# A change to a kernel

A Trainium2 kernel in Tile for eight cores. Each change is traced through the code before it is run; then its result is given, and at the end why.

## The inputs

From the reference program:

~~~python
D_MODEL = 1024
BATCH = 1
SEQ = 512
DEPTH = 1
D_A = 1024
CONV_A = 3
D_B = 1024
CONV_B = 31
D_C = 1024
N_HEADS_C = 8
HEAD_C = D_C // N_HEADS_C
CHUNK = 128
N_BRANCH = 3
SPLITS = (D_A, 2 * D_A, 3 * D_A, 3 * D_A + D_B, 3 * D_A + 2 * D_B, 3 * D_A + 2 * D_B + 2 * D_C)
D_IN = 3 * D_A + 2 * D_B + 2 * D_C + N_BRANCH * D_MODEL
N_GROUPS_MOE = 4
EXPERTS_PER_GROUP = 8
N_EXPERTS = N_GROUPS_MOE * EXPERTS_PER_GROUP
TOP_K = 2
D_FF_EXPERT = 512
MOE_BLOCK = 128
RMS_EPS = 1e-6
LN_EPS = 1e-5
kernel_name = "hybrid_conv_gmlp_hmoe_encoder"
_drawn_inputs = setup_float32
def setup_float32(seed: int = 0) -> dict:
    key = jax.random.key(0)
    ks = jax.random.split(key, 26)
    def nrm(k, shape, scale):
        return jax.random.normal(k, shape, jnp.float32) * scale
    def gain(k, shape):
        return 1.0 + 0.02 * jax.random.normal(k, shape, jnp.float32)
    L, D = DEPTH, D_MODEL
    return {
        "x": nrm(ks[0], (BATCH, SEQ, D), 1.0),
        "norm_mix": gain(ks[1], (L, D)),
        "w_in": nrm(ks[2], (L, D, D_IN), D ** -0.5),
        "conv_a": nrm(ks[3], (L, CONV_A, D_A), CONV_A ** -0.5),
        "w_a_out": nrm(ks[4], (L, D_A, D), D_A ** -0.5),
        "conv_b": nrm(ks[5], (L, CONV_B, D_B), CONV_B ** -0.5),
        "ln_b_g": gain(ks[6], (L, D_B)),
        "ln_b_b": nrm(ks[7], (L, D_B), 0.02),
        "w_b_out": nrm(ks[8], (L, D_B, D), D_B ** -0.5),
        "ln_c_g": gain(ks[9], (L, D_C)),
        "ln_c_b": nrm(ks[10], (L, D_C), 0.02),
        "w_s": nrm(ks[11], (L, N_HEADS_C, CHUNK, CHUNK), CHUNK ** -0.5),
        "b_s": gain(ks[12], (L, N_HEADS_C, CHUNK)),
        "w_c_out": nrm(ks[13], (L, D_C, D), D_C ** -0.5),
        "w_o": nrm(ks[14], (L, D, D), D ** -0.5),
        "norm_ffn": gain(ks[15], (L, D)),
        "w_group": nrm(ks[16], (L, D, N_GROUPS_MOE), D ** -0.5),
        "b_group": nrm(ks[17], (L, N_GROUPS_MOE), 0.01),
        "w_router": nrm(ks[18], (L, D, N_EXPERTS), D ** -0.5),
        "b_router": nrm(ks[19], (L, N_EXPERTS), 0.01),
        "w1": nrm(ks[20], (L, N_EXPERTS, D, D_FF_EXPERT), D ** -0.5),
        "w3": nrm(ks[21], (L, N_EXPERTS, D, D_FF_EXPERT), D ** -0.5),
        "w2": nrm(ks[22], (L, N_EXPERTS, D_FF_EXPERT, D), D_FF_EXPERT ** -0.5),
        "norm_final": gain(ks[23], (D,)),
    }
def setup_float32(seed=0):
    import zlib
    import numpy as np
    out = dict(_drawn_inputs(seed))
    spreads = {}
    factors = {'ln_b_g': 14.351,
     'ln_b_b': 16.005,
     'ln_c_g': 17.052,
     'ln_c_b': 17.515,
     'b_s': 16.673,
     'b_group': 23.65,
     'b_router': 19.996,
     'norm_final': 8.436,
     'norm_ffn': 4.401}
    for name, (base, spread) in spreads.items():
        noise = np.random.default_rng([zlib.crc32(name.encode()), seed]).standard_normal(out[name].shape)
        drawn = base * np.exp(spread * noise) if base else spread * noise
        out[name] = __import__('jax').numpy.asarray(drawn.astype(out[name].dtype))
    for name, factor in factors.items():
        out[name] = (out[name] * factor).astype(out[name].dtype)
    return out
def setup_inputs():
    return {k: jnp.asarray(v).astype(jnp.bfloat16) for k, v in setup_float32(0).items()}
~~~

## The kernel

This version passes the check below.

~~~python
import concourse.bass as bass
import concourse.tile as tile
from concourse import mybir
DT = mybir.dt
F32, F32R, BF16, F16, U32, I32 = DT.float32, DT.float32r, DT.bfloat16, DT.float16, DT.uint32, DT.int32
AF = mybir.ActivationFunctionType
ALU = mybir.AluOpType
AX = mybir.AxisListType
PSUM = bass.MemoryType.PSUM
GROUPS = [list(range(8))]
D = 1024
T = 512
FF = 512
NCH = 4
CORES = ("core_a", "core_b", "hbm")
def input_shard_spec():
    return {
        "conv_a": (None, None, CORES),
        "conv_b": (None, None, CORES),
        "w_a_out": (None, None, CORES),
        "w_b_out": (None, None, CORES),
        "w_c_out": (None, None, CORES),
        "w_o": (None, None, CORES),
        "ln_b_g": (None, CORES),
        "ln_b_b": (None, CORES),
        "ln_c_g": (None, CORES),
        "ln_c_b": (None, CORES),
        "w_s": (None, CORES, None, None),
        "b_s": (None, CORES, None),
        "w_group": (None, CORES, None),
        "w_router": (None, CORES, None),
    }
def kernel(tc, ins, outs):
    nc = tc.nc
    out = outs[0]
    pools = []
    def pool(**kw):
        p = tc.tile_pool(**kw)
        pools.append(p)
        return p.__enter__()
    const = pool(name="const", bufs=1)
    scr = pool(name="scr", bufs=1)
    ps = pool(name="ps", bufs=7, space=PSUM)
    psf = pool(name="psf", bufs=1, space=PSUM)
    dram = pool(name="dram", bufs=1, space=bass.MemoryType.DRAM)
    KB = 1024
    OFS = dict(ZC=0, ZA=8, ZB=16, hT=24, diag=40, LG=132, Y0=0, Y1=4, OF0=16, OF1=64, X2s=8, MT0=124, MT1=128, X2=140,
               xe=32, ye0=20, ye1=22, ye2=68, ye3=70, w1_3=40, w3_3=48, w2_3=56, zero=73,
               xt=84, junk0=92, junk1=94, rsd=96, onesf=98, hident=98.5, fill=99)
    for g in range(3):
        for i, n in enumerate(("w1", "w3", "w2")):
            OFS[f"{n}_{g}"] = 76 + 24 * g + 8 * i
    OFS["w2_2"] = 24
    ORDER = ["val", "gate", "v", "u", "xa", "ca", "ba", "ga", "gc", "gb"]
    for i, n in enumerate(ORDER):
        OFS["w_" + n] = 55.5 + 4 * (i % 5)
        OFS["raw_" + n] = 100 + 2 * i
    WOF = dict(vraw=16.5, RSB=0, RSB2=2, v=4, vn=6, u=8, val=10, sg=12, zp=14, gt=4, zc=10, zt=12, xa=6, tp=16.5, t0=20.75,
               zn=18.75, sh=4, th=8, t_ga=22.75, t_gc=24.75, t_gb=26.75, macc=14, tmp=16.5, tmp2=18.75, x2T=10, S=18.75,
               sa0=0, sa1=2, ac0=4, ac1=5, yc_in=28.75, ya_in=29.75, yb_in=30.75, m16_0=6, m16_1=6.5, x2b=7, of0=12, of1=12.5, og0=0, og1=1, acc=28.75, prod0=20.75, prod1=22.75, prod2=24.75, prod3=26.75, pair=14, iota=8, islot=9, x2q=16.5, xer=22.75)
    wk = pool(name="wk", bufs=1)
    def wt(shape, dtype, name):
        return wk.tile(shape, dtype, name=name, offset=int(WOF[name] * KB))
    ov = pool(name="ov", bufs=1)
    def big(shape, dtype, name):
        return ov.tile(shape, dtype, name=name, offset=int(OFS[name] * KB))
    def bank(shape, dtype=F32):
        return ps.tile(shape, dtype, tag="bank", name="bank")
    pid = nc.sync.partition_id()
    pid_v = nc.vector.partition_id()
    ctx = nc.allow_non_contiguous_dma(reason="weight column slices")
    ctx.__enter__()
    sched = tc.manual_schedule()
    sched.__enter__()
    xt = big([128, NCH, D], BF16, "xt")
    xin = ins["x"][0].rearrange("(c p) d -> p c d", p=128)
    w_in = ins["w_in"][0].rearrange("(k p) n -> p k n", p=128)
    BL = dict(xa=0, ba=1, ca=2, val=3, gate=4, u=5, v=6, ga=7, gb=8, gc=9)
    wraw, wr = {}, {}
    def load_x(c):
        nc.sync.dma_start(out=xt[:, c, :], in_=xin[:, c, :])
    def load_w(nme):
        w = big([128, 8, 128], BF16, "raw_" + nme)
        nc.sync.dma_start(out=w[:], in_=w_in[:, :, bass.ds(pid * 128 + BL[nme] * 1024, 128)])
        wraw[nme] = w
    def conv_w(nme, eng=None):
        r = big([128, 8, 128], F32R, "w_" + nme)
        if eng is None:
            nc.gpsimd.tensor_copy(out=r[:], in_=wraw[nme][:])
        else:
            nc.scalar.activation(out=r[:], in_=wraw[nme][:], func=AF.Copy)
        wr[nme] = r
    g8 = const.tile([8, 128], BF16, name="g8")
    rows = const.tile([46, 128], BF16, name="rows")
    nc.sync.dma_start(out=g8[:], in_=ins["norm_mix"][0].rearrange("(k p) -> k p", p=128))
    load_x(0)
    load_x(1)
    load_x(2)
    load_x(3)
    load_w("val")
    nc.sync.dma_start(out=rows[0:31, :], in_=ins["conv_b"][0])
    load_w("gate")
    load_w("v")
    wsb = const.tile([128, 128], BF16, name="wsb")
    bs_row = const.tile([1, 128], BF16, name="bs_row")
    identf = const.tile([128, 128], F32, name="identf")
    nc.gpsimd.memset(identf[:], 1.0)
    nc.gpsimd.affine_select(out=identf[:], in_=identf[:], pattern=[[-1, 128]], compare_op=ALU.is_equal,
                            fill=0.0, base=0, channel_multiplier=1)
    nhalf = const.tile([128, NCH], F32, name="nhalf")
    nc.vector.memset(nhalf[:], -0.5)
    warm = const.tile([128, 1], F32, name="warm")
    nc.scalar.activation(out=warm[:], in_=nhalf[:, 0:1], func=AF.Gelu_apprx_tanh)
    identb = const.tile([128, 128], BF16, name="identb")
    nc.vector.tensor_copy(out=identb[:], in_=identf[:])
    onesb = const.tile([128, 128], BF16, name="onesb")
    nc.gpsimd.memset(onesb[:], 1.0)
    onesf = big([128, 128], F32, "onesf")
    nc.gpsimd.memset(onesf[:], 1.0)
    ident2 = const.tile([128, 128], BF16, name="ident2")
    nc.vector.tensor_scalar_mul(out=ident2[:], in0=identf[:], scalar1=2.0)
    hident = big([128, 128], F32, "hident")
    nc.vector.tensor_scalar_mul(out=hident[:], in0=identf[:], scalar1=0.5)
    def inv_sqrt(dst, src):
        nc.gpsimd.tensor_tensor(out=dst, in0=src, in1=nhalf[:, 0:src.shape[1]], op=ALU.pow)
    for lo_, n, src in (
        (31, 3, ins["conv_a"][0]),
        (34, 1, ins["ln_c_g"][:, :]),
        (35, 1, ins["ln_c_b"][:, :]),
        (36, 1, ins["ln_b_g"][:, :]),
        (37, 1, ins["ln_b_b"][:, :]),
        (38, 8, ins["norm_ffn"][0].rearrange("(k p) -> k p", p=128)),
    ):
        nc.gpsimd.dma_start(out=rows[lo_:lo_ + n, :], in_=src)
    pfill = psf.tile([128, T], F32, name="pfill")
    ofill = big([128, T], BF16, "fill")
    nc.vector.memset(ofill[:], 1.0)
    def fill(n, src=None):
        src = ofill[:] if src is None else src
        for _ in range(n):
            nc.tensor.matmul(pfill[:, 0:src.shape[1]], lhsT=src[:, 0:128], rhs=src, start=True, stop=True)
    zp = wt([128, T + 32], F32R, "zp")
    nc.gpsimd.memset(zp[:, 0:16].bitcast(F32), 0.0)
    nc.gpsimd.memset(zp[:, 16 + T:].bitcast(F32), 0.0)
    AGP = "R p f -> S p R f"
    lc_sa = const.tile([128, 8, 2 * NCH], F32, name="lc_sa")
    lb_sa = const.tile([128, 8, 2 * NCH], F32, name="lb_sa")
    ZC = big([128, 8, T], F16, "ZC")
    ZA = big([128, 8, T], F16, "ZA")
    ZB = big([128, 8, T], F16, "ZB")
    MT = [big([128, 8, 256], F16, f"MT{h}") for h in range(2)]
    LG = big([128, 8, NCH, 37], F32, "LG")
    X2 = big([128, 8, NCH, 128], BF16, "X2")
    block = tc.collective(replica_groups=GROUPS, sems=9,
                          shared_outs=[t[:] for t in (lc_sa, lb_sa, ZC, ZA, ZB, *MT, LG, X2)])
    cc = block.__enter__()
    s0, sl, sc, sa_, sb, *sm_, r0, r1 = cc.sems
    def gather_channels(dst, src, sem):
        return cc.remote_dma_broadcast_einops(dst[:], src[:], remote_sem=sem, repeat="R (a k) f -> S (R a) k f",
                                              sizes={"k": 8})
    ss = const.tile([128, NCH], F32, name="ss")
    rs = const.tile([128, NCH], F32, name="rs")
    gmix = const.tile([128, 8], F32, name="gmix")
    cv = const.tile([128, 46], F32, name="cv")
    p = bank([128, 8], BF16)
    nc.tensor.transpose(p[:], g8[:], identb[0:8, 0:8])
    nc.vector.tensor_copy(out=gmix[:], in_=p[:])
    fill(2)
    hT = big([128, 8, T], F32R, "hT")
    p_val = bank([128, T])
    pxt = {}
    def x_transpose(c):
        if c == 3:
            ts = [bank([128, 4, 128], BF16) for i in range(2)]
        else:
            t = bank([128, 8, 128], BF16)
            ts = [t[:, 0:4], t[:, 4:8]]
        for k in range(8):
            nc.tensor.transpose(ts[k // 4][:, k % 4, :], xt[:, c, k * 128:(k + 1) * 128], identb[:])
        pxt[c] = ts if c == 3 else t
    def x_square(c):
        junk = big([128, D], BF16, f"junk{c % 2}")
        nc.scalar.activation(out=junk[:], in_=xt[:, c, :], func=AF.Square, accum_out=ss[:, c:c + 1])
    def x_chunk(c):
        cs = slice(c * 128, (c + 1) * 128)
        if c == 3:
            nc.vector.tensor_mul(out=hT[:, 0:4, cs], in0=pxt[c][0][:],
                                 in1=gmix[:, 0:4].unsqueeze(2).to_broadcast((128, 4, 128)))
            for k in range(4, 8):
                nc.scalar.activation(out=hT[:, k, cs], in_=pxt[c][1][:, k - 4, :], func=AF.Copy, scale=gmix[:, k:k + 1])
        else:
            nc.vector.tensor_mul(out=hT[:, :, cs], in0=pxt[c][:], in1=gmix[:].unsqueeze(2).to_broadcast((128, 8, 128)))
    def half(nme, p, h):
        for k in range(8):
            nc.tensor.matmul(p[:, h * 256:(h + 1) * 256], lhsT=wr[nme][:, k, :], rhs=hT[:, k, h * 256:(h + 1) * 256],
                             start=k == 0, stop=k == 7)
    x_transpose(0)
    x_transpose(1)
    x_square(0)
    x_chunk(0)
    x_square(1)
    x_chunk(1)
    x_transpose(2)
    x_transpose(3)
    fill(2)
    p_cv = bank([128, 46], BF16)
    nc.tensor.transpose(p_cv[:], rows[:], identb[0:46, 0:46])
    fill(2)
    x_square(2)
    x_chunk(2)
    x_square(3)
    conv_w("val")
    nc.scalar.activation(out=cv[:], in_=p_cv[:], func=AF.Copy)
    x_chunk(3)
    nc.gpsimd.tensor_scalar(out=rs[:], in0=ss[:], scalar1=1.0 / D, scalar2=1e-6, op0=ALU.mult, op1=ALU.add)
    inv_sqrt(rs[:], rs[:])
    half("val", p_val, 0)
    half("val", p_val, 1)
    conv_w("gate")
    xs = const.tile([128, NCH, 128], BF16, name="xs")
    def proj(nme, ks=range(8), p=None):
        p = bank([128, T]) if p is None else p
        for k in ks:
            nc.tensor.matmul(p[:], lhsT=wr[nme][:, k, :], rhs=hT[:, k, :], start=k == 0, stop=k == 7)
        return p
    def allgather(dst, src, pat):
        with tc.collective(replica_groups=GROUPS, shared_outs=[dst], sems=1) as cc:
            (recv,) = cc.sems
            inc = cc.remote_dma_broadcast_einops(dst, src, remote_sem=recv, repeat=pat)
            cc.wait_inc(recv, inc, acquire=[dst])
    def ln_finish(sa, nme):
        sm = const.tile([128, 2 * NCH], F32, name=nme + "_sm")
        nc.vector.tensor_reduce(out=sm[:], in_=sa[:].rearrange("p r f -> p f r"), axis=AX.X, op=ALU.add)
        m2 = const.tile([128, NCH], F32, name=nme + "_m2")
        nc.vector.scalar_tensor_tensor(out=m2[:], in0=sm[:, 0:NCH], scalar=1.0 / D / D, in1=sm[:, 0:NCH],
                                       op0=ALU.mult, op1=ALU.mult)
        rstd = const.tile([128, NCH], F32, name=nme + "_rstd")
        nc.vector.scalar_tensor_tensor(out=rstd[:], in0=sm[:, NCH:], scalar=1.0 / D, in1=m2[:], op0=ALU.mult,
                                       op1=ALU.subtract)
        nc.vector.tensor_scalar(out=rstd[:], in0=rstd[:], scalar1=0.0, scalar2=1e-5, op0=ALU.max, op1=ALU.add)
        inv_sqrt(rstd[:], rstd[:])
        mv = const.tile([128, NCH], F32, name=nme + "_mv")
        nc.vector.tensor_scalar_mul(out=mv[:], in0=sm[:, 0:NCH], scalar1=1.0 / D)
        return mv, rstd
    def sumsq(dst, src):
        sq = scr.tile([128, 128], F32, name="sq", tag="sq")
        nc.vector.scalar_tensor_tensor(out=sq[:], in0=src, scalar=1.0, in1=src, op0=ALU.mult, op1=ALU.mult,
                                       accum_out=dst)
    diag = big([128, 31, 128], F32R, "diag")
    NPE = 25
    todo = list(range(NPE))
    def diags(n, eng):
        for _ in range(min(n, len(todo))):
            k = todo.pop(0)
            if eng is nc.vector:
                nc.vector.tensor_scalar_mul(out=diag[:, k, :], in0=hident[:], scalar1=cb[:, k:k + 1])
            else:
                nc.scalar.activation(out=diag[:, k, :], in_=hident[:], func=AF.Copy, scale=cb[:, k:k + 1])
    load_w("u")
    nc.sync.dma_start(out=wsb[:], in_=ins["w_s"][0, 0])
    nc.sync.dma_start(out=bs_row[:], in_=ins["b_s"][0])
    for nme in ("xa", "ca", "ba", "ga", "gc", "gb"):
        load_w(nme)
    conv_w("v")
    rsd = big([128, NCH, 128], F32, "rsd")
    nc.vector.tensor_mul(out=rsd[:], in0=identf[:].unsqueeze(1).to_broadcast((128, NCH, 128)),
                         in1=rs[:].unsqueeze(2).to_broadcast((128, NCH, 128)))
    nc.vector.tensor_copy(out=xs[:], in_=xt[:, :, bass.ds(pid_v * 128, 128)])
    p_rs = bank([128, T])
    nc.tensor.matmul(p_rs[:], lhsT=onesf[:], rhs=rsd[:].rearrange("p c f -> p (c f)"), start=True, stop=True)
    cb, ca_w, gffn = cv[:, 0:31], cv[:, 31:34], cv[:, 38:46]
    lcg, lcb, lbg, lbb = (cv[:, i:i + 1] for i in (34, 35, 36, 37))
    diags(3, nc.vector)
    diags(4, nc.scalar)
    RSB = wt([128, T], F32, "RSB")
    nc.scalar.activation(out=RSB[:], in_=p_rs[:], func=AF.Copy)
    conv_w("u")
    conv_w("xa")
    diags(4, nc.vector)
    val = wt([128, T], F32, "val")
    nc.vector.tensor_mul(out=val[:], in0=p_val[:], in1=RSB[:])
    diags(5, nc.scalar)
    p = proj("gate")
    diags(1, nc.vector)
    sg = wt([128, T], F32, "sg")
    nc.vector.tensor_mul(out=sg[:], in0=p[:], in1=RSB[:])
    nc.scalar.activation(out=sg[:], in_=sg[:], func=AF.Tanh, scale=0.5)
    diags(2, nc.vector)
    nc.vector.scalar_tensor_tensor(out=zp[:, 16:16 + T], in0=sg[:], scalar=1.0, in1=val[:], op0=ALU.add, op1=ALU.mult)
    diags(3, nc.scalar)
    p = proj("v")
    diags(1, nc.vector)
    vraw = wt([128, T], F32, "vraw")
    nc.vector.tensor_mul(out=vraw[:], in0=p[:], in1=RSB[:])
    nc.scalar.activation(out=vraw[:], in_=vraw[:], func=AF.Gelu_apprx_tanh)
    diags(5, nc.vector)
    diags(5, nc.scalar)
    conv_w("ca")
    conv_w("ba")
    conv_w("ga")
    cbh = const.tile([128, 31 - NPE], F32, name="cbh")
    nc.vector.tensor_scalar_mul(out=cbh[:], in0=cb[:, NPE:], scalar1=0.5)
    acc = wt([128, T], F32, "acc")
    prod = [wt([128, T], F32, f"prod{i}") for i in range(28 - NPE)]
    def tap(k):
        return zp[:, 1 + k:1 + k + T].bitcast(F32), cbh[:, k - NPE:k - NPE + 1]
    for k in range(28, 31):
        src, w = tap(k)
        if k == 28:
            nc.vector.tensor_scalar_mul(out=acc[:], in0=src, scalar1=w)
        else:
            nc.vector.scalar_tensor_tensor(out=acc[:], in0=src, scalar=w, in1=acc[:], op0=ALU.mult, op1=ALU.add)
    def product(i):
        q = prod[i]
        src, w = tap(NPE + i)
        nc.scalar.activation(out=q[:], in_=src, func=AF.Copy, scale=w)
        if i:
            nc.gpsimd.tensor_add(out=prod[0][:], in0=prod[0][:], in1=q[:])
    product(0)
    product(1)
    pz = bank([128, T])
    def taps(lo_, hi_):
        for k in range(lo_, hi_):
            nc.tensor.matmul(pz[:], lhsT=diag[:, k, :], rhs=zp[:, 1 + k:1 + k + T], start=k == 0, stop=k == NPE - 1)
    def to_tokens(dst, src, st, hook=None):
        p = bank([128, NCH, 128])
        for c in range(NCH):
            nc.tensor.transpose(p[:, c, :], src[:, c * 128:(c + 1) * 128], identf[:])
        for c in range(NCH):
            nc.scalar.activation(out=dst[:, c, :], in_=p[:, c, :], func=AF.Copy, accum_out=st[:, c:c + 1])
            sumsq(st[:, NCH + c:NCH + c + 1], dst[:, c, :])
            if hook is not None and c == 2:
                hook()
    taps(0, 8)
    v = wt([128, NCH, 128], F32, "v")
    lc_st = const.tile([128, 2 * NCH], F32, name="lc_st")
    to_tokens(v, vraw, lc_st)
    ybuf = dram.tile([T, D], BF16, name="ybuf")
    zero0 = const.tile([128, 256], BF16, name="zero")
    nc.gpsimd.memset(zero0[:], 0.0)
    zero2 = const.tile([128, 256], BF16, name="zero2")
    def zero_rows(c):
        zero = zero0 if c == 0 else zero2
        nc.sync.dma_start(out=ybuf[c * 128:(c + 1) * 128, :].rearrange("p (a f) -> p a f", a=4),
                          in_=zero[:].unsqueeze(1).to_broadcast((128, 4, 256)))
    wo = {}
    def load_wo(nme, after=False):
        t = const.tile([128, 8, 128], BF16, name=nme)
        if after:
            nc.gpsimd.memset(t[:, 0, 0:1], 0.0)
        nc.sync.dma_start(out=t[:], in_=ins[nme][0].rearrange("(p k) n -> p k n", k=8))
        wo[nme] = t
    WX = {n: ins[n][0].rearrange("e (k p) f -> e p k f", p=128) for n in ("w1", "w3", "w2")}
    W1, W3, W2 = {}, {}, {}
    WD = dict(w1=W1, w3=W3, w2=W2)
    def load_expert(nme, g, after=False):
        shape = [128, 4, D] if nme == "w2" else [128, 8, FF]
        t = big(shape, BF16, f"{nme}_{g}")
        if after:
            nc.gpsimd.memset(t[:, 0, 0:1], 0.0)
        nc.sync.dma_start(out=t[:], in_=WX[nme][bass.ds(pid + 8 * g, 1)].rearrange("o p k f -> (o p) k f"))
        WD[nme][g] = t
    def load_part(nme, g, lo_, hi_, after=False):
        if g not in WD[nme]:
            WD[nme][g] = big([128, 8, FF], BF16, f"{nme}_{g}")
        t = WD[nme][g][:, lo_:hi_, :]
        if after:
            nc.gpsimd.memset(t[:, 0, 0:1], 0.0)
        nc.sync.dma_start(out=t, in_=WX[nme][bass.ds(pid + 8 * g, 1), :, lo_:hi_, :].rearrange("o p k f -> (o p) k f"))
    def load_w2(g, lo_, hi_, after=False):
        if g not in W2:
            W2[g] = big([128, 4, D], BF16, f"w2_{g}")
        t = W2[g][:, :, lo_:hi_]
        if after:
            nc.gpsimd.memset(t[:, 0, 0:1], 0.0)
        nc.sync.dma_start(out=t, in_=WX["w2"][bass.ds(pid + 8 * g, 1), :, :, lo_:hi_].rearrange(
            "o p k f -> (o p) k f"))
    inc = cc.remote_dma_broadcast_einops(lc_sa[:], lc_st[:], remote_sem=s0, repeat=AGP)
    cc.wait_inc(s0, inc, acquire=[lc_sa[:]])
    pw = bank([128, 128], BF16)
    nc.tensor.transpose(pw[:], wsb[:], identb[:])
    wsT = const.tile([128, 128], F32R, name="wsT")
    nc.vector.tensor_copy(out=wsT[:], in_=pw[:])
    wsTb = const.tile([128, 128], BF16, name="wsTb")
    nc.vector.tensor_copy(out=wsTb[:], in_=pw[:])
    load_expert("w1", 0)
    load_wo("w_c_out", True)
    product(2)
    load_wo("w_a_out")
    load_wo("w_b_out")
    load_wo("w_o")
    wgr_b = const.tile([128, 36], BF16, name="wgr_b")
    nc.sync.dma_start(out=wgr_b[:, 0:4], in_=ins["w_group"][0])
    nc.sync.dma_start(out=wgr_b[:, 4:36], in_=ins["w_router"][0])
    bias_b = const.tile([128, 36], BF16, name="bias_b")
    nc.sync.dma_start(out=bias_b[:, 0:4], in_=ins["b_group"][0].partition_broadcast(128))
    nc.sync.dma_start(out=bias_b[:, 4:36], in_=ins["b_router"][0].partition_broadcast(128))
    zero_rows(0)
    taps(8, 20)
    p2 = bank([128, 2, 128])
    nc.tensor.matmul(p2[:, 0, :], lhsT=onesb[:], rhs=wsTb[:], start=True, stop=True)
    nc.tensor.matmul(p2[:, 1, :], lhsT=onesb[0:1, :], rhs=bs_row[:], start=True, stop=True)
    taps(20, NPE)
    nc.vector.tensor_add(out=acc[:], in0=acc[:], in1=prod[0][:])
    zc = wt([128, T], F32, "zc")
    nc.vector.tensor_add(out=zc[:], in0=pz[:], in1=acc[:])
    vm, vr = ln_finish(lc_sa, "lc")
    hb = const.tile([128, 2], F32, name="hb")
    nc.vector.tensor_scalar_mul(out=hb[:], in0=cv[:, 36:38], scalar1=0.5)
    hbg, hbb = hb[:, 0:1], hb[:, 1:2]
    tp = wt([128, T + 2], F32, "tp")
    nc.vector.memset(tp[:, 0:1], 0.0)
    nc.vector.memset(tp[:, T + 1:], 0.0)
    ya_in = wt([128, T], F16, "ya_in")
    yb_in = wt([128, T], F16, "yb_in")
    G = {}
    def gate(nme, p):
        t = wt([128, T], F32, "t_" + nme)
        nc.vector.tensor_mul(out=t[:], in0=p[:], in1=RSB[:])
        nc.scalar.activation(out=t[:], in_=t[:], func=AF.Tanh, scale=0.5)
        G[nme] = t
    p_u = proj("u", range(0, 4))
    zt = wt([128, NCH, 128], F32, "zt")
    lb_st = const.tile([128, 2 * NCH], F32, name="lb_st")
    to_tokens(zt, zc, lb_st, lambda: nc.vector.memset(zero2[:], 0.0))
    zero_rows(1)
    proj("u", range(4, 8), p_u)
    inc_l = cc.remote_dma_broadcast_einops(lb_sa[:], lb_st[:], remote_sem=sl, repeat=AGP)
    load_expert("w3", 0)
    load_w2(0, 0, 512)
    vn = wt([128, NCH, 128], F32R, "vn")
    for c in range(NCH):
        nc.vector.tensor_scalar(out=vn[:, c, :], in0=v[:, c, :], scalar1=vm[:, c:c + 1], scalar2=vr[:, c:c + 1],
                                op0=ALU.subtract, op1=ALU.mult)
    rct = const.tile([128, 128], F32, name="rct")
    nc.scalar.activation(out=rct[:], in_=p2[:, 0, :], func=AF.Copy, scale=lcb)
    nc.vector.tensor_add(out=rct[:], in0=rct[:], in1=p2[:, 1, :])
    RSB2 = wt([128, T], F32, "RSB2")
    nc.vector.tensor_mul(out=RSB2[:], in0=RSB[:], in1=RSB[:])
    u = wt([128, T], F32, "u")
    nc.vector.tensor_mul(out=u[:], in0=p_u[:], in1=RSB[:])
    nc.scalar.activation(out=u[:], in_=u[:], func=AF.Gelu_apprx_tanh)
    nc.scalar.activation(out=warm[:], in_=warm[:], func=AF.Exp)
    conv_w("gc")
    p_xa = proj("xa")
    pc = bank([128, NCH, 128])
    for c in range(NCH):
        nc.tensor.matmul(pc[:, c, :], lhsT=vn[:, c, :], rhs=wsT[:], start=True, stop=True)
    xa = wt([128, T], F32, "xa")
    nc.vector.tensor_mul(out=xa[:], in0=p_xa[:], in1=RSB2[:])
    p = proj("ca")
    cc.wait_inc(sl, inc_l, acquire=[lb_sa[:]])
    zm, zr = ln_finish(lb_sa, "lb")
    gt = wt([128, NCH, 128], F32, "gt")
    nc.vector.scalar_tensor_tensor(out=gt[:], in0=pc[:], scalar=lcg,
                                   in1=rct[:].unsqueeze(1).to_broadcast((128, NCH, 128)), op0=ALU.mult, op1=ALU.add)
    yc_in = wt([128, T], F16, "yc_in")
    nc.vector.tensor_mul(out=yc_in[:], in0=gt[:].rearrange("p c f -> p (c f)"), in1=u[:])
    inc_c = gather_channels(ZC, yc_in, sc)
    conv_w("gb")
    zn = wt([128, NCH, 128], F32, "zn")
    for c in range(NCH):
        nc.vector.tensor_scalar(out=zn[:, c, :], in0=zt[:, c, :], scalar1=zm[:, c:c + 1], scalar2=zr[:, c:c + 1],
                                op0=ALU.subtract, op1=ALU.mult)
    nc.vector.tensor_mul(out=tp[:, 1:1 + T], in0=p[:], in1=xa[:])
    p_ba = proj("ba")
    pzn = bank([128, T])
    for c in range(NCH):
        nc.tensor.transpose(pzn[:, c * 128:(c + 1) * 128], zn[:, c, :], identf[:])
    t0 = wt([128, T], F32, "t0")
    nc.vector.tensor_scalar_mul(out=t0[:], in0=tp[:, 0:T], scalar1=ca_w[:, 0:1])
    nc.vector.scalar_tensor_tensor(out=t0[:], in0=tp[:, 1:1 + T], scalar=ca_w[:, 1:2], in1=t0[:],
                                   op0=ALU.mult, op1=ALU.add)
    p_ga = proj("ga")
    sh = wt([128, T], F32, "sh")
    th = wt([128, T], F32, "th")
    nc.scalar.activation(out=sh[:], in_=pzn[:], func=AF.Identity, scale=hbg, bias=hbb)
    nc.scalar.activation(out=th[:], in_=pzn[:], func=AF.Tanh, scale=hbg, bias=hbb)
    nc.vector.scalar_tensor_tensor(out=yb_in[:], in0=th[:], scalar=1.0, in1=sh[:], op0=ALU.add, op1=ALU.mult)
    inc_b = gather_channels(ZB, yb_in, sb)
    nc.vector.scalar_tensor_tensor(out=t0[:], in0=tp[:, 2:2 + T], scalar=ca_w[:, 2:3], in1=t0[:],
                                   op0=ALU.mult, op1=ALU.add)
    nc.vector.tensor_mul(out=t0[:], in0=t0[:], in1=RSB[:])
    nc.vector.tensor_mul(out=ya_in[:], in0=p_ba[:], in1=t0[:])
    inc_a = gather_channels(ZA, ya_in, sa_)
    load_part("w1", 1, 0, 4, True)
    load_w2(0, 512, 1024)
    gate("ga", p_ga)
    gate("gc", proj("gc"))
    gate("gb", proj("gb"))
    cc.wait_inc(sc, inc_c, acquire=[ZC[:]])
    cc.wait_inc(sb, inc_b, acquire=[ZB[:]])
    cc.wait_inc(sa_, inc_a, acquire=[ZA[:]])
    upper = const.tile([128, 128], BF16, name="upper")
    nc.gpsimd.affine_select(out=upper[:], in_=onesb[:], pattern=[[1, 128]], compare_op=ALU.is_ge,
                            fill=0.0, base=0, channel_multiplier=-1)
    iota = wt([128, 512], F16, "iota")
    nc.gpsimd.iota(out=iota[:], pattern=[[1, 512]], base=1, channel_multiplier=0,
                   allow_small_or_imprecise_dtypes=True)
    meta = const.tile([128, NCH, 3], F16, name="meta")
    nc.gpsimd.iota(out=meta[:, :, 0], pattern=[[128, NCH]], base=0, channel_multiplier=1,
                   allow_small_or_imprecise_dtypes=True)
    nc.gpsimd.memset(meta[:, :, 2], 1.0)
    eps6 = const.tile([128, 1], F32, name="eps6")
    nc.gpsimd.memset(eps6[:], 1e-6)
    ones1 = const.tile([128, 1], F32, name="ones1")
    nc.gpsimd.memset(ones1[:], 1.0)
    gofs = const.tile([1, NCH], BF16, name="gofs")
    nc.gpsimd.iota(out=gofs[:], pattern=[[512, NCH]], base=0, channel_multiplier=0,
                   allow_small_or_imprecise_dtypes=True)
    islot = wt([128, 512], F16, "islot")
    nc.gpsimd.iota(out=islot[:], pattern=[[512, 4], [1, 128]], base=1, channel_multiplier=0,
                   allow_small_or_imprecise_dtypes=True)
    tokf = const.tile([128, NCH], F32, name="tokf")
    nc.gpsimd.iota(out=tokf[:], pattern=[[128, NCH]], base=1, channel_multiplier=1,
                   allow_small_or_imprecise_dtypes=True)
    gw = const.tile([128, 36], F32, name="gw")
    nc.vector.tensor_scalar_mul(out=gw[:], in0=wgr_b[:], scalar1=gffn[:, bass.ds(pid_v, 1)])
    biasf = const.tile([128, 36], F32, name="biasf")
    nc.vector.tensor_copy(out=biasf[:], in_=bias_b[:])
    macc = wt([128, T], F32, "macc")
    tmp = wt([128, T], F32, "tmp")
    tmp2 = wt([128, T], F32, "tmp2")
    m16 = [wt([128, 256], F16, f"m16_{h}") for h in range(2)]
    inc_m = []
    def branch(Z, wn, gn, dst, hs_):
        p = bank([128, T])
        for r in range(8):
            nc.tensor.matmul(p[:, hs_], lhsT=wo[wn][:, r, :], rhs=Z[:, r, hs_], start=r == 0, stop=r == 7)
        nc.vector.scalar_tensor_tensor(out=dst[:, hs_], in0=G[gn][:, hs_], scalar=1.0, in1=p[:, hs_], op0=ALU.add,
                                       op1=ALU.mult)
    branch(ZC, "w_c_out", "gc", macc, slice(0, T))
    for h in range(2):
        hs_ = slice(h * 256, (h + 1) * 256)
        branch(ZB, "w_b_out", "gb", tmp, hs_)
        nc.vector.tensor_add(out=macc[:, hs_], in0=macc[:, hs_], in1=tmp[:, hs_])
        branch(ZA, "w_a_out", "ga", tmp2, hs_)
        nc.vector.tensor_add(out=m16[h][:], in0=macc[:, hs_], in1=tmp2[:, hs_])
        inc_m.append(gather_channels(MT[h], m16[h], sm_[h]))
        if h == 0:
            load_part("w3", 1, 0, 2, True)
    load_part("w1", 1, 4, 8, True)
    load_part("w3", 1, 2, 7)
    own = const.tile([128, NCH, 64], BF16, name="own")
    for c in range(NCH):
        nc.vector.tensor_scalar(out=own[:, c, :], in0=iota[:, bass.ds(pid_v * 64, 64)], scalar1=tokf[:, c:c + 1],
                                scalar2=None, op0=ALU.is_equal)
    pair = const.tile([128, 128], F32, name="pair")
    nc.vector.tensor_reduce(out=pair[:, 0:32], in_=identf[:].rearrange("p (h t) -> p t h", h=4), axis=AX.X, op=ALU.add)
    nc.vector.tensor_copy(out=pair[:, 32:64], in_=pair[:, 0:32])
    nc.vector.tensor_copy(out=pair[:, 64:128], in_=pair[:, 0:64])
    Z3 = ZC[:, 0, :]
    px = [bank([128, 256]) for h in range(2)]
    for c in range(NCH):
        nc.tensor.matmul(px[c // 2][:, c % 2 * 128:(c % 2 + 1) * 128], lhsT=xs[:, c, :], rhs=ident2[:], start=c % 2 == 0,
                         stop=False, skip_group_check=True)
    fill(3, Z3)
    for h in range(2):
        cc.wait_inc(sm_[h], inc_m[h], acquire=[MT[h][:]])
    x2T = wt([128, T], F32, "x2T")
    x2q = wt([128, T], BF16, "x2q")
    pts = [bank([128, 2, 128]), bank([128, 2, 128])]
    pl = bank([128, NCH, 37])
    lg = const.tile([128, NCH, 37], F32, name="lg")
    x2b = wt([128, NCH, 128], BF16, "x2b")
    for h in range(2):
        hs_ = slice(h * 256, (h + 1) * 256)
        for r in range(8):
            nc.tensor.matmul(px[h][:], lhsT=wo["w_o"][:, r, :], rhs=MT[h][:, r, :], start=False,
                             stop=r == 7, skip_group_check=True)
        nc.scalar.activation(out=x2T[:, hs_], in_=px[h][:], func=AF.Copy, scale=0.5)
        nc.scalar.activation(out=x2q[:, hs_], in_=px[h][:], func=AF.Square, scale=0.5)
    def logits(h):
        for c in (2 * h, 2 * h + 1):
            nc.tensor.matmul(pl[:, c, 0:36], lhsT=x2T[:, c * 128:(c + 1) * 128], rhs=gw[:], start=True, stop=True)
        for c in (2 * h, 2 * h + 1):
            nc.tensor.matmul(pl[:, c, 36:37], lhsT=x2q[:, c * 128:(c + 1) * 128], rhs=onesb[:, 0:1], start=True, stop=True)
    def x2_tokens(h):
        for c in (2 * h, 2 * h + 1):
            nc.tensor.transpose(pts[h][:, c % 2, :], x2T[:, c * 128:(c + 1) * 128], identf[:])
    logits(0)
    logits(1)
    x2_tokens(0)
    x2_tokens(1)
    mb = [bank([128, 512]) for i in range(5)]
    for b in mb:
        nc.tensor.matmul(b[:], lhsT=zero0[:, 0:128].bitcast(F16), rhs=Z3, start=True, stop=True)
    nc.vector.tensor_copy(out=lg[:], in_=pl[:])
    nc.vector.tensor_copy(out=x2b[:, 0:2, :], in_=pts[0][:])
    nc.vector.tensor_copy(out=x2b[:, 2:4, :], in_=pts[1][:])
    inc = cc.remote_dma_broadcast_einops(LG[:], lg[:], remote_sem=r0, repeat="R p c f -> S p R c f")
    inc1 = cc.remote_dma_broadcast_einops(X2[:], x2b[:], remote_sem=r1, repeat="R p c f -> S p R c f")
    load_part("w3", 1, 7, 8, True)
    zero_rows(2)
    load_expert("w2", 1, True)
    zero_rows(3)
    load_expert("w1", 2, True)
    gfin_b = const.tile([128, 256], BF16, name="gfin_b")
    for h in range(4):
        nc.sync.dma_start(out=gfin_b[h * 32:(h + 1) * 32, :],
                          in_=ins["norm_final"][h * 256:(h + 1) * 256].partition_broadcast(32))
    cc.wait_inc(r0, inc, acquire=[LG[:]])
    L = const.tile([128, NCH, 37], F32, name="L")
    nc.vector.tensor_reduce(out=L[:, :, 36], in_=LG[:, :, :, 36].rearrange("p r c -> p c r"), axis=AX.X, op=ALU.add)
    rt = const.tile([128, NCH], F32, name="rt")
    nc.vector.tensor_scalar(out=rt[:], in0=L[:, :, 36], scalar1=1.0 / D, scalar2=1e-6, op0=ALU.mult, op1=ALU.add)
    inv_sqrt(rt[:], rt[:])
    nc.vector.tensor_reduce(out=L[:, :, 0:36], in_=LG[:, :, :, 0:36].rearrange("p r c f -> p c f r"), axis=AX.X,
                            op=ALU.add)
    cc.wait_inc(r1, inc1, acquire=[X2[:]])
    block.__exit__(None, None, None)
    X2s = big([128, 8, NCH, 128], BF16, "X2s")
    def scale_x2(c):
        if c == 3:
            nc.gpsimd.tensor_scalar_mul(out=X2s[:, :, c, :], in0=X2[:, :, c, :], scalar1=rt[:, c:c + 1])
        else:
            nc.scalar.activation(out=X2s[:, :, c, :], in_=X2[:, :, c, :], func=AF.Copy, scale=rt[:, c:c + 1])
    scale_x2(3)
    for nme, g in (("w3", 2), ("w2", 2), ("w1", 3), ("w3", 3)):
        load_expert(nme, g, True)
    load_w2(3, 0, 512, True)
    load_w2(3, 512, 768)
    load_w2(3, 768, 1024)
    lo = const.tile([128, NCH, 36], F32, name="lo")
    bg = biasf[:, 0:4].unsqueeze(1).to_broadcast((128, NCH, 4))
    lg4 = lo[:, :, 0:4]
    def expert_logits(c):
        nc.vector.scalar_tensor_tensor(out=lo[:, c, 4:36], in0=L[:, c, 4:36], scalar=rt[:, c:c + 1], in1=biasf[:, 4:36],
                                       op0=ALU.mult, op1=ALU.add)
    nc.vector.tensor_mul(out=lg4, in0=L[:, :, 0:4], in1=rt[:].unsqueeze(2).to_broadcast((128, NCH, 4)))
    expert_logits(0)
    nc.vector.tensor_add(out=lg4, in0=lg4, in1=bg)
    expert_logits(1)
    gm = const.tile([128, NCH], F32, name="gm")
    nc.vector.reduce_max(out=gm[:], in_=lg4, axis=AX.X)
    expert_logits(2)
    gmB = gm[:].unsqueeze(2).to_broadcast((128, NCH, 4))
    other = const.tile([128, NCH, 4], F32, name="other")
    nc.vector.tensor_tensor(out=other[:], in0=lo[:, :, 0:4], in1=gmB, op=ALU.is_lt)
    expert_logits(3)
    gd = const.tile([128, NCH, 4], F32, name="gd")
    nc.vector.tensor_sub(out=gd[:], in0=lo[:, :, 0:4], in1=gmB)
    em = const.tile([128, NCH, 4, 8], F32, name="em")
    nc.vector.scalar_tensor_tensor(out=em[:], in0=other[:].unsqueeze(3).to_broadcast((128, NCH, 4, 8)), scalar=-1e30,
                                   in1=lo[:, :, 4:36].rearrange("p c (g e) -> p c g e", g=4), op0=ALU.mult, op1=ALU.add)
    scale_x2(0)
    ge = const.tile([128, NCH, 4], F32, name="ge")
    nc.scalar.activation(out=ge[:], in_=gd[:], func=AF.Exp)
    scale_x2(1)
    mx = const.tile([128, NCH, 8], F32, name="mx")
    for c in range(NCH):
        nc.vector.max(out=mx[:, c, :], in_=em[:, c].rearrange("p g e -> p (g e)"))
    me = em[:, :, :, bass.ds(pid_v, 1)].rearrange("p c g o -> p c (g o)")
    selg = const.tile([128, NCH, 4], BF16, name="selg")
    nc.vector.tensor_tensor(out=selg[:], in0=me, in1=mx[:, :, 1:2].to_broadcast((128, NCH, 4)), op=ALU.is_ge)
    for _ in range(13):
        nc.tensor.matmul(pfill[:, 0:128], lhsT=identf[:], rhs=LG[:].rearrange("p r c f -> p (r c f)")[:, 0:128], start=True,
                         stop=True)
    pp = mb[3][:, 0:16].rearrange("p (c g) -> p c g", g=4)
    pc = mb[4][:, 0:4]
    for c in range(NCH):
        nc.tensor.matmul(pp[:, c, :], lhsT=onesb[0:1, :], rhs=gofs[:], start=True, stop=False)
        for b in range(c):
            nc.tensor.matmul(pp[:, c, :], lhsT=onesb[:], rhs=selg[:, b, :], start=False, stop=False)
        nc.tensor.matmul(pp[:, c, :], lhsT=upper[:], rhs=selg[:, c, :], start=False, stop=True)
    for c in range(NCH):
        nc.tensor.matmul(pc, lhsT=onesb[:], rhs=selg[:, c, :], start=c == 0, stop=c == NCH - 1)
    fill(6, X2[:, 0].rearrange("p c f -> p (c f)"))
    dd = const.tile([128, NCH, 2], F32, name="dd")
    nc.vector.tensor_reduce(out=dd[:, :, 0], in_=me, axis=AX.X, op=ALU.max)
    nc.vector.tensor_sub(out=dd[:, :, 0], in0=dd[:, :, 0], in1=mx[:, :, 0])
    nc.vector.tensor_sub(out=dd[:, :, 1], in0=mx[:, :, 1], in1=mx[:, :, 0])
    slot = const.tile([128, NCH], F32, name="slot")
    sj = const.tile([128, NCH, 4], F32, name="sj")
    for c in range(NCH):
        nc.vector.scalar_tensor_tensor(out=sj[:, c, :], in0=selg[:, c, :], scalar=1.0, in1=pp[:, c, :], op0=ALU.mult,
                                       op1=ALU.mult, accum_out=slot[:, c:c + 1])
    cnt = const.tile([128, 6], I32, name="cnt")
    top_f = const.tile([128, 1], F32, name="top_f")
    counts = const.tile([128, 4], F32, name="counts")
    S = wt([128, NCH, 512], BF16, "S")
    def select(c):
        nc.vector.tensor_scalar(out=S[:, c, :], in0=islot[:], scalar1=slot[:, c:c + 1], scalar2=None, op0=ALU.is_equal)
    nc.vector.tensor_reduce(out=top_f[:], in_=pc, axis=AX.X, op=ALU.max)
    nc.vector.tensor_scalar(out=cnt[:, 0:4], in0=pc, scalar1=1.0, scalar2=128.0, op0=ALU.max, op1=ALU.min)
    nc.vector.tensor_copy(out=cnt[:, 5:6], in_=top_f[:])
    for c in range(NCH):
        select(c)
    ed = const.tile([128, NCH, 2], F32, name="ed")
    nc.scalar.activation(out=ed[:], in_=dd[:], func=AF.Exp)
    scale_x2(2)
    gsum = const.tile([128, NCH], F32, name="gsum")
    nc.vector.tensor_reduce(out=gsum[:], in_=ge[:], axis=AX.X, op=ALU.add)
    den = const.tile([128, NCH], F32, name="den")
    nc.vector.scalar_tensor_tensor(out=den[:], in0=ed[:, :, 1], scalar=1.0, in1=gsum[:], op0=ALU.add, op1=ALU.mult)
    nc.vector.reciprocal(out=den[:], in_=den[:])
    nc.vector.tensor_mul(out=meta[:, :, 1], in0=ed[:, :, 0], in1=den[:])
    nc.vector.tensor_copy(out=counts[:], in_=pc)
    sched.__exit__(None, None, None)
    sched = tc.manual_schedule(engines={mybir.EngineType.SP, mybir.EngineType.PE, mybir.EngineType.Pool})
    sched.__enter__()
    gB = gffn.unsqueeze(2)
    scatters = []
    def moe_round(rnd, between):
        acs, ye = {}, {}
        cn = cnt
        if rnd:
            cn = const.tile([128, 4], I32, name="cn")
            c2 = const.tile([128, 4], F32, name="c2")
            nc.vector.tensor_scalar(out=c2[:], in0=counts[:], scalar1=-128.0 * rnd, scalar2=1.0, op0=ALU.add,
                                    op1=ALU.max)
            nc.vector.tensor_scalar_min(out=cn[:], in0=c2[:], scalar1=128.0)
            nc.vector.tensor_scalar_add(out=slot[:], in0=slot[:], scalar1=-128.0)
            for c in range(NCH):
                select(c)
        shp = [nc.tensor.shape_register(g) for g in range(4)]
        PEN = [mybir.EngineType.PE]
        _, ns = nc.values_load_multi_w_load_instructions(
            cn[0:1, 0:4], engines=PEN, min_val=1, max_val=128, skip_runtime_bounds_check_because="clamped to 1..128")
        for g in range(4):
            nc.tensor.move_shape([shp[g]], [[(1, ns[g])]])
        tag = "r" if rnd else ""
        ms = const.tile([128, 4, 3], F32, name="ms" + tag)
        idx = const.tile([128, 4], U32, name="idx" + tag)
        xe = wt([128, 8, 4, 128], BF16, "xer") if rnd else big([128, 8, 4, 128], BF16, "xe")
        banks = [0]
        def mbank():
            banks[0] += 1
            return mb[(banks[0] - 1) % 5]
        def matmul_n(g, o, lhsT, rhs, start, stop):
            nc.tensor.matmul(o.shape_from_register(shp[g]), lhsT=lhsT, rhs=rhs.shape_from_register(shp[g]), start=start,
                             stop=stop)
        def gather(k):
            p = mbank()
            for c in range(NCH):
                for g in range(4):
                    gs = slice(g * 128, (g + 1) * 128)
                    nc.tensor.matmul(p[:, gs].shape_from_register(shp[g]), lhsT=X2s[:, k, c, :],
                                     rhs=S[:, c, gs].shape_from_register(shp[g]), start=c == 0 and g == 0,
                                     stop=c == NCH - 1, skip_group_check=True)
            o = xe[:, k].rearrange("p g n -> p (g n)")
            if k % 2:
                nc.vector.tensor_scalar_mul(out=o, in0=p[:], scalar1=gffn[:, k:k + 1])
            else:
                nc.scalar.activation(out=o, in_=p[:], func=AF.Copy, scale=gffn[:, k:k + 1])
        def up(g, wait=lambda: None):
            pa, pb = (mbank()[:].rearrange("p (f n) -> p f n", f=4) for i in range(2))
            for W, pq in ((W1[g], pa), (W3[g], pb)):
                if W is W3[g]:
                    wait()
                for f in range(4):
                    for k in range(8):
                        matmul_n(g, pq[:, f, :], W[:, k, f * 128:(f + 1) * 128], xe[:, k, g, :], k == 0, k == 7)
            sa = wt([128, 4, 128], F32, f"sa{g % 2}")
            nc.scalar.activation(out=sa[:], in_=pa, func=AF.Silu)
            ac = wt([128, 4, 128], BF16, f"ac{g % 2}")
            nc.vector.tensor_mul(out=ac[:], in0=sa[:], in1=pb)
            acs[g] = ac
        def down(g, before_scatter=lambda: None):
            y = ye[g] = big([128, D], BF16, f"ye{0 if rnd and g == 3 else g}")
            for i, (a, b) in enumerate(((0, 512), (512, 768), (768, 1024)) if g == 3 else ((0, 512), (512, 1024))):
                p = mbank()
                for f in range(4):
                    nc.tensor.matmul(p[:, 0:b - a], lhsT=acs[g][:, f, :], rhs=W2[g][:, f, a:b], start=f == 0,
                                     stop=f == 3)
                if i == 1:
                    nc.scalar.activation(out=y[:, a:b], in_=p[:, 0:b - a], func=AF.Copy, scale=ms[:, g, 1:2])
                else:
                    nc.vector.tensor_scalar_mul(out=y[:, a:b], in0=p[:, 0:b - a], scalar1=ms[:, g, 1:2])
            before_scatter()
            sc_ = nc.gpsimd.indirect_dma_start(out=ybuf[:, :],
                                         out_offset=bass.IndirectOffsetOnAxis(ap=idx[:, g:g + 1], axis=0),
                                         in_=y[:], in_offset=None, bounds_check=T - 1, oob_is_err=False)
            for o in scatters:
                tc.declare_no_dep(sc_.ins, o.ins, reason="different rows")
            scatters.append(sc_)
        for k in range(8):
            gather(k)
        pm = mbank()[:, 0:16].rearrange("p (g w) -> p g w", g=4)
        for g in range(4):
            for c in range(NCH):
                nc.tensor.matmul(pm[:, g, 0:3], lhsT=S[:, c, g * 128:(g + 1) * 128], rhs=meta[:, c, :],
                                 start=c == 0, stop=c == NCH - 1)
        nc.vector.tensor_copy(out=ms[:], in_=pm[:, :, 0:3])
        ixf = const.tile([128, 4], F32, name="ixf")
        nc.vector.tensor_scalar(out=ixf[:], in0=ms[:, :, 2], scalar1=-4096.0, scalar2=4096.0, op0=ALU.mult,
                                op1=ALU.add)
        nc.vector.tensor_add(out=ixf[:], in0=ixf[:], in1=ms[:, :, 0])
        nc.vector.tensor_copy(out=idx[:], in_=ixf[:])
        up(0)
        up(1)
        down(0)
        up(2)
        down(1)
        down(2)
        up(3, own_x2 if rnd == 0 else lambda: None)
        fill(3, X2[:, 0].rearrange("p c f -> p (c f)"))
        down(3, between)
    Y = [big([128, 8, 256], BF16, f"Y{q}") for q in range(2)]
    OF = [big([128, 8, 256], BF16, f"OF{q}") for q in range(2)]
    block = tc.collective(replica_groups=GROUPS, shared_outs=[t[:] for t in Y + OF], sems=4)
    cc = block.__enter__()
    sy, so = cc.sems[0:2], cc.sems[2:4]
    po = [bank([128, 256]) for q in range(2)]
    def own_x2():
        for q in range(2):
            for h in range(4):
                for c in range(NCH):
                    nc.tensor.matmul(po[q][h * 32:(h + 1) * 32, :], lhsT=own[:, c, q * 32:(q + 1) * 32],
                                     rhs=X2[:, 2 * h:2 * h + 2, c, :], start=c == 0, stop=False, skip_group_check=True,
                                     tile_position=(0, h * 32))
    top = nc.values_load(cnt[0:1, 5:6], min_val=0, max_val=T, skip_runtime_bounds_check_because="a count of tokens")
    def more_rounds():
        fill(7, X2[:, 0].rearrange("p c f -> p (c f)"))
        with tc.If(top > 128):
            moe_round(1, lambda: None)
            with tc.If(top > 256):
                moe_round(2, lambda: None)
                moe_round(3, lambda: None)
    moe_round(0, more_rounds)
    fill(13, X2[:, 0].rearrange("p c f -> p (c f)"))
    sched.__exit__(None, None, None)
    sched = tc.manual_schedule()
    sched.__enter__()
    nc.scalar.activation(out=warm[:], in_=slot[:, 0:1], func=AF.Sqrt, scale=0.0, bias=eps6[:])
    yv = ybuf[:, :].rearrange("(s q t) (h d) -> q s t h d", q=2, t=32, h=4)
    incs = [cc.remote_dma_broadcast_einops(Y[q][:], yv[q], remote_sem=sy[q],
                                           rearrange="R S t h d -> S (h t) R d") for q in range(2)]
    og = []
    fss = const.tile([128, 2], F32, name="fss")
    fr = const.tile([128, 2], F32, name="fr")
    for q in range(2):
        pf = mb[q][:, 0:1]
        fq = fr[:, q:q + 1]
        cc.wait_inc(sy[q], incs[q], acquire=[Y[q][:]])
        for r in range(8):
            nc.tensor.matmul(po[q][:], lhsT=identb[:], rhs=Y[q][:, r, :], start=False, stop=r == 7, skip_group_check=True)
        fsq = scr.tile([128, 256], BF16, name="fsq", tag="sq")
        nc.scalar.activation(out=fsq[:], in_=po[q][:], func=AF.Square, accum_out=fss[:, q:q + 1])
        og.append(wt([128, 256], F32, f"og{q}"))
        nc.vector.tensor_mul(out=og[q][:], in0=po[q][:], in1=gfin_b[:])
        nc.tensor.matmul(pf, lhsT=pair[:], rhs=fss[:, q:q + 1], start=True, stop=True)
        nc.scalar.activation(out=fq, in_=pf, func=AF.Sqrt, scale=1.0 / D, bias=eps6[:])
        nc.vector.reciprocal(out=fq, in_=fq)
        of = wt([128, 256], BF16, f"of{q}")
        nc.vector.tensor_scalar_mul(out=of[:], in0=og[q][:], scalar1=fq)
        inc = cc.remote_dma_broadcast_einops(OF[q][:], of[:], remote_sem=so[q], repeat=AGP)
        cc.wait_inc(so[q], inc, acquire=[OF[q][:]])
    block.__exit__(None, None, None)
    oap = out[0].rearrange("(r q t) (h d) -> q h t r d", q=2, t=32, h=4)
    for q in range(2):
        for h in range(4):
            eng = nc.sync if h % 2 else nc.scalar
            eng.dma_start(out=oap[q, h], in_=OF[q][h * 32:(h + 1) * 32, :, :])
    sched.__exit__(None, None, None)
    ctx.__exit__(None, None, None)
    for p in reversed(pools):
        p.__exit__(None, None, None)
~~~

## The check

Each version is built for the chip and then run in the instruction-level simulator with its race detector on. The run must end, and the outputs must be finite and agree with the reference within bounds. A version can fail by a data race, a semaphore race, a deadlock, NaN or inf, wrong values, a read of memory that it has not written, or a refusal by the build. The simulator fills memory that was never written with NaN and refuses most reads of bytes that still belong to an earlier tile. Tile gives a tile its slot at its first write; tiles of one tag take their slots in the order in which the code first writes them, while other ready work may be reordered; a deadlock over slots is found when the kernel is built.

## Change 1, to the kernel above

~~~diff
--- before.py
+++ after.py
@@ -696,6 +696,10 @@
     nc.vector.reciprocal(out=den[:], in_=den[:])
     nc.vector.tensor_mul(out=meta[:, :, 1], in0=ed[:, :, 0], in1=den[:])
     nc.vector.tensor_copy(out=counts[:], in_=pc)
+    total = const.tile([128, 1], F32, name="total")
+    nc.vector.tensor_reduce(out=total[:], in_=counts[:], axis=AX.X, op=ALU.add)
+    nc.vector.tensor_scalar(out=total[:], in0=total[:], scalar1=-6.0, scalar2=1024.0, op0=ALU.mult, op1=ALU.add)
+    nc.vector.tensor_scalar(out=cnt[:, 4:5], in0=total[:], scalar1=1.0, scalar2=512.0, op0=ALU.max, op1=ALU.min)
     sched.__exit__(None, None, None)
     sched = tc.manual_schedule(engines={mybir.EngineType.SP, mybir.EngineType.PE, mybir.EngineType.Pool})
     sched.__enter__()
@@ -793,7 +797,7 @@
         up(2)
         down(1)
         down(2)
-        up(3, own_x2 if rnd == 0 else lambda: None)
+        up(3, spare if rnd == 0 else lambda: None)
         fill(3, X2[:, 0].rearrange("p c f -> p (c f)"))
         down(3, between)
     Y = [big([128, 8, 256], BF16, f"Y{q}") for q in range(2)]
@@ -810,15 +814,25 @@
                                      rhs=X2[:, 2 * h:2 * h + 2, c, :], start=c == 0, stop=False, skip_group_check=True,
                                      tile_position=(0, h * 32))
     top = nc.values_load(cnt[0:1, 5:6], min_val=0, max_val=T, skip_runtime_bounds_check_because="a count of tokens")
+    def spare():
+        shp = nc.tensor.shape_register(4)
+        _, (w,) = nc.values_load_multi_w_load_instructions(
+            cnt[0:1, 4:5], engines=[mybir.EngineType.PE], min_val=1, max_val=512,
+            skip_runtime_bounds_check_because="clamped to 1..512")
+        nc.tensor.move_shape([shp], [[(1, w)]])
+        for _ in range(7):
+            nc.tensor.matmul(pfill[:].shape_from_register(shp), lhsT=onesb[:], rhs=X2[:, 0].rearrange("p c f -> p (c f)").shape_from_register(shp),
+                             start=True, stop=True)
     def more_rounds():
-        fill(7, X2[:, 0].rearrange("p c f -> p (c f)"))
+        own_x2()
+        fill(3, X2[:, 0].rearrange("p c f -> p (c f)"))
         with tc.If(top > 128):
             moe_round(1, lambda: None)
             with tc.If(top > 256):
                 moe_round(2, lambda: None)
                 moe_round(3, lambda: None)
     moe_round(0, more_rounds)
-    fill(13, X2[:, 0].rearrange("p c f -> p (c f)"))
+    fill(7, X2[:, 0].rearrange("p c f -> p (c f)"))
     sched.__exit__(None, None, None)
     sched = tc.manual_schedule()
     sched.__enter__()
~~~

### Trace

1. Hunks, in order.
 - Hunk 1: after `counts`, a new `const` tile `total` [128,1] F32, and three DVE instructions ending in a write of `cnt[:, 4:5]` (I32, a column not written before).
 - Hunk 2: the hook passed to `up(3, ...)` in round 0 becomes `spare` instead of `own_x2`.
 - Hunk 3: new `spare()`: shape register 4 on PE, a PE load of `cnt[0:1, 4:5]`, `move_shape`, and seven matmuls into `pfill` reading `onesb` and `X2[:, 0]`.
 - Hunk 3, `more_rounds`: `fill(7, ...)` becomes `own_x2()` plus `fill(3, ...)`.
 - Hunk 3, end: `fill(13, ...)` after round 0 becomes `fill(7, ...)`. No semaphore or pool tag of the collectives is named.

2. Values in hunk 1. `counts` is written by `nc.vector.tensor_copy(out=counts[:], in_=pc)`, all four columns. The reduce over X of [128,4] gives [128,1], the same shape relation as `top_f` from `pc`. With per-expert counts of, say, 30, 35, 28, 33, the sum is 126; 126 * -6 + 1024 = 268; clamped to 1..512 it stays 268. With a sum of 0 it is 1024, clamped to 512; with a sum of 300 it is -776, clamped to 1. All are exact in FP32, and all partitions hold the same count because `lhsT=onesb[:]` sums over every partition. So the loaded value lies in 1..512 on any data.

3. Legality in hunk 1. All three operations are VectorE with SBUF operands, output F32 twice and I32 once; SBUF has no 4-byte-write restriction, and these are 4-byte anyway. `cnt` is `[128, 6]`, so column 4 is in range. The read-after-write chain `counts` → `total` → `total` → `cnt` sits on one engine. The Trainium skill (VectorE page) warns that DRAIN does not make a same-engine read-after-write safe; here these are pool tiles, whose waits Tile generates from the tracked accesses, and no `tile_critical` surrounds them. Closed by the tile accesses themselves.

4. Does the new column collide with other uses of `cnt`? `cnt[:, 0:4]` and `cnt[:, 5:6]` are written earlier on DVE; PE reads `cn[0:1, 0:4]` with `cn = cnt` in round 0, and `top` reads `cnt[0:1, 5:6]`. Column 4 is bytes 16..19 of each partition, disjoint from 0..15 and 20..23. Later rounds use a separate `cn` tile. The only reader of column 4 is `spare`, traced after the write, so a producer exists under that name and the edge is DVE → PE.

5. Space. `total` takes 4 bytes, padded to 32 per partition. Fixed ranges: `ov` ends at X2, 140 + 8 = 148 KiB; `wk` ends at `yb_in`, 30.75 + 1 = 31.75 KiB. The `const` tiles sum to about 20.4 KiB (the four `wo` tiles 8 KiB of it), and `scr` adds 0.5 KiB. That is near 201 KiB against about 208 KiB; 32 bytes do not matter.

6. Name resolution in hunk 2. `moe_round` names `spare` before the `def`, but the name is looked up when `moe_round(0, more_rounds)` runs, after `def spare`. In rounds 1 to 3 the conditional takes the lambda. Inside `up`, `wait()` is reached only when `W is W3[g]`; `W1[3]` and `W3[3]` are different tiles, so `spare` runs exactly once, between the W1 and W3 matmuls of expert 3.

7. Could `spare` disturb the shape used by the following `matmul_n(3, ...)`? `matmul_n` uses `shp[g]`, registers 0..3, set at the head of the round. `spare` has its own local `shp` from `shape_register(4)`, and the closure variable in `moe_round` is a different name scope. Registers 0..3 keep their counts for the W3 pass. In rounds 1 to 3 registers 0..3 are set again and register 4 is not used. Whether an index of 4 is available is not printed; the Trainium skill does not state a number of shape registers, so no failure can be derived from it.

8. Matmul operands in `spare`. The pattern is `[[(1, w)]]`, one free dimension with step 1. `pfill[:]` is [128, 512] F32, one 2 KiB bank; `X2[:, 0]` flattened is 4 * 128 = 512 contiguous BF16 elements; `onesb` is BF16 [128,128]. With w = 1 one column is written, with w = 512 exactly the bank. `min_val=1, max_val=512` matches the clamp. Dtypes are BF16 on both sides. No overrun at either end.

9. Is `pfill` ever read? Only `fill`, the thirteen warm matmuls and `spare` write it, each with `start=True`. All are TensorE writes, which complete in program order by the Trainium skill's TensorE page, and no other engine touches that bank. Columns left over for w < 512 have no reader. `pfill` lives in pool `psf`, so it takes no slot of tag `bank`.

10. Is `X2` intact at all reads? It was acquired by `cc.wait_inc(r1, inc1, acquire=[X2[:]])`. Its range is 140..148 KiB. The nearest neighbour is `w3_2` at 132..140 KiB, ending where X2 begins; `ye` lies at 20..24 and 68..72, `Y` at 0..8, `OF` at 16..20 and 64..68. Nothing overwrites X2, and the closing `fill(7, X2...)` reads it later still, as a read that is live before and after. `own` is a `const` tile written long before.

11. The move of `own_x2`. Before, `po[0]` and `po[1]` were first written inside `up(3)`; now inside `more_rounds`, run by `before_scatter()` in `down(3)` of round 0, after its matmuls and evacuations are traced. Suspicion: does `po` still get slots? Tag `bank` has 7: `mb` holds 5 through the rounds (`mb[0]` and `mb[1]` to the end, `pf = mb[q][:, 0:1]`). Earlier holders `px`, `pl` and `pts` have last readers `x2q`, `lg` and `x2b`, all before the rounds. Two slots remain for two `po` tiles. The first write also still stands outside `tc.If(top > 128)`, so it happens on every path.

12. Accumulation in `po`. For q = 0, h = 0: c = 0 has `start=True`, c = 1..3 accumulate; then h = 1 starts partitions 32..63, and so on to h = 3 at 96..127; then q = 1. A start clears bits for its bank and its own 32-partition quadrant, so h = 1 does not clear h = 0. Later `po[q]` receives the eight `Y` matmuls with `start=False`, adding on set bits. Between lie `fill` into `pfill` and possible extra rounds into `mb`, other banks. The residual is added once, since `spare` replaced the old call rather than keeping both.

13. Neighbours and ordering. PE, SP and Pool are in the manually scheduled set, so on PE the order is: down(3) matmuls, `own_x2`, `fill(3)`, the If, then `fill(7)`. The scatter of expert 3 waits on its `y` writes, not on `po`. Could PE waiting on `cnt[4]` close a cycle? Its producers are `counts` and `total`, which need only `pc` from `mb[4]`, whose matmuls precede the round. No cycle. The first round use of `mb[4]` must wait for `counts` to read `pc`, an edge already present.

14. Shortened fills. `fill` results feed nothing, so 13 → 7 and 7 → 3 alter only timing; no wait or increment went with them.

15. Weighing. No race, unwritten read, slot cycle or value change follows from the printed lines. The riskiest new access is the register-shaped matmul into `pfill`, bounded by `op0=ALU.max, op1=ALU.min` to 1..512 and one bank; what stays open is the register index 4 in the builder. The forecast is that the version passes.

Verdict before the run: it passes the check (chance of passing: 85 in 100).

### Result

The version passed the check.

## Why change 1 passed

A near version deadlocked:

~~~text
concourse.bass_interp.DeadlockException: Deadlock detected!
Tile w2_0_505 (needed by I-506, InstDMACopy from kernel.py::376) is waiting for a slot of tag 'offset=94208 bytes=8192 bufs=1 align_bytes=32' of pool 'ov' (bufs=1); live tiles on the bytes of that tag's free slots: fill_161.
If tiles on the same bytes must be live at the same time, give one of them other bytes, for example with offset= or a larger ring window.
Core 0, ins I-610, InstDMACopy from kernel.py::369 deadlocked waiting for instruction I-506, InstDMACopy from kernel.py::376 to start in instruction I-610
[cut]
~~~

From that version to this one:

~~~diff
--- before.py
+++ after.py
@@ -822,5 +822,5 @@
         nc.tensor.move_shape([shp], [[(1, w)]])
         for _ in range(7):
-            nc.tensor.matmul(pfill[:].shape_from_register(shp), lhsT=onesb[:], rhs=ofill[:].shape_from_register(shp),
+            nc.tensor.matmul(pfill[:].shape_from_register(shp), lhsT=onesb[:], rhs=X2[:, 0].rearrange("p c f -> p (c f)").shape_from_register(shp),
                              start=True, stop=True)
     def more_rounds():
~~~

The riskiest place is the moving operand of the seven added matmuls: whatever `spare` reads must keep its bytes until expert 3's up pass. The passing line reads `X2[:, 0]`, and X2 owns 140 to 148 KiB of `ov`. No later tile is placed there, and `fill(7, X2[:, 0]...)` reads it later anyway.

The near version read `ofill[:]`. That tile, "fill" at 99 KiB, covers bytes 101376 to 102400. `w2_0` sits at 76 + 16 = 92 KiB, 94208 to 102400, so the two share the last 1024 bytes. With `ofill` read in `spare`, its release comes after `down(0)`, and `down(0)` reads `W2[0]`. The load of `w2_0` waits for the release, so the cycle closes. The message names this pair: `w2_0_505` waits for its slot and the live tile is `fill_161`. I-610, a later DMA copy (likely from `load_part`), waits behind I-506.

In the passing kernel the last reads of `ofill` are the early `fill(2)` calls, before the load. The deciding rule, one live tile per byte range, comes from the message and the printed offsets. Tile found the cycle, so the near version gave no program. A chip run of the passing version is not run.

The trace in hindsight. The forecast was right. Step 10 decided it: it followed X2's byte range of 140 to 148 KiB against its neighbours and its later read, which is the property the near version lost with `ofill`. The `const` sum in step 5 comes to 20928 bytes, 20.4 KiB. Step 7 left open whether shape register index 4 exists; the pass settles that for the build and the simulator. Step 13 sought a cycle through `cnt` and found none, as the pass confirms.

To carry over. When a late instruction gains a read of a tile at a fixed offset, compare that tile's byte range with every later tile on those bytes, and check that the later tile's readers do not precede the new read.
